# A change to a kernel

A Trainium2 kernel in Tile. Each change is traced through the code before it is run; then its result is given, and at the end why.

## The inputs

From the reference program:

~~~python
D_MODEL = 1024
BATCH = 1
SEQ = 256
DEPTH = 2
GRID_W = 64
CTX_LEN = 256
N_MIXERS = 3
CHUNK = 64
EPS = 1e-6
ALPHA = (2 * DEPTH) ** 0.25
BETA = (8 * DEPTH) ** -0.25
M_INNER = 2 * D_MODEL
M_HEADS = 4
M_DV = M_INNER // M_HEADS
M_DQK = M_DV // 2
M_CONV = 3
A_HEADS = 8
A_QLORA = 384
A_KVLORA = 256
A_DNOPE = 128
A_DROPE = 64
A_DV = 128
ROPE_BASE = 10000.0
Q_BLOCK = 128
G_HEADS = 4
G_DK = D_MODEL // (2 * G_HEADS)
G_DV = D_MODEL // G_HEADS
G_RANK = 16
G_TAU = 16.0
FFN_DIM = 2816
FFN_CONV = 3
kernel_name = "hybrid_mlstm_mla_gla_convffn_trunk"
~~~

The reference program's inputs, by name, type and shape:

~~~text
x: float32 [1, 256, 1024]
c: float32 [1, 1024]
ctx: float32 [1, 256, 1024]
c_ctx: float32 [1024]
ada_w: float32 [2, 1024, 6144]
ada_b: float32 [2, 6144]
ln_g: float32 [2, 2, 1024]
ln_b: float32 [2, 2, 1024]
ffn_w_in: float32 [2, 1024, 5632]
ffn_conv_w: float32 [2, 3, 2816]
ffn_conv_b: float32 [2, 2816]
ffn_w_out: float32 [2, 2816, 1024]
m_w_up: float32 [1, 1024, 2048]
m_conv_w: float32 [1, 3, 2048]
m_conv_b: float32 [1, 2048]
m_w_qk: float32 [1, 2048, 2048]
m_w_v: float32 [1, 2048, 2048]
m_w_gates: float32 [1, 2, 2048, 8]
m_b_gates: float32 [1, 2, 8]
m_w_og: float32 [1, 1024, 2048]
m_norm_g: float32 [1, 2048]
m_w_out: float32 [1, 2048, 1024]
a_w_dq: float32 [1, 1024, 384]
a_q_norm: float32 [1, 384]
a_w_uq: float32 [1, 384, 1536]
a_w_dkv: float32 [1, 1024, 320]
a_kv_norm: float32 [1, 256]
a_w_ukv: float32 [1, 256, 2048]
a_w_out: float32 [1, 1024, 1024]
g_w_qk: float32 [0, 1024, 1024]
g_w_v: float32 [0, 1024, 1024]
g_w_r: float32 [0, 1024, 1024]
g_w_a1: float32 [0, 2, 1024, 16]
g_w_a2: float32 [0, 2, 16, 512]
g_b_a: float32 [0, 2, 512]
g_norm_g: float32 [0, 1024]
g_w_out: float32 [0, 1024, 1024]
~~~

## The kernel

This version passes the check below. Parts that the changes do not touch are left out, as marked.

~~~python
import numpy as np
from contextlib import ExitStack
import concourse.bass as bass
import concourse.tile as tile
from concourse import mybir
F32 = mybir.dt.float32
F32R = mybir.dt.float32r
I32 = mybir.dt.int32
AF = mybir.ActivationFunctionType
ALU = mybir.AluOpType
AX = mybir.AxisListType
D = 1024
SEQ = 256
# ... lines 14 to 16 left out
GRID_W = 64
EPS = 1e-6
ALPHA = float((2 * DEPTH) ** 0.25)
F = 2816
NF = F // 128
H0 = 4
H1 = 8
DN, DR, DV = 128, 64, 128
ROPE_BASE = 10000.0
NEG = -1e30
# ... lines 27 to 33 stand in the diff
    a = w.reshape(k, 128, w.shape[1])[kt0:kt0 + nkt, :, m * 128:(m + 1) * 128]
    return a.transpose(1, 0, 2).reshape(128, nkt * 128)
def _mov(w, kt0, nkt):
    k = w.shape[0] // 128
# ... lines 38 to 47 stand in the diff
        for c in range(4):
            add(("og", s, c), 1024)
    for s in range(4):
        for c in range(8):
            add(("v", s, c), 1024)
    for c in range(2):
        add(("gates", 0, c), 1024)
    for h in range(H0):
# ... lines 56 to 89 stand in the diff
    ws = np.zeros((len(ids), 128, CW), np.float32)
    wg = i["m_w_gates"][0]
    gz = np.zeros((2 * D, 128), np.float32)
# ... lines 93 to 95 left out
    ukv = i["a_w_ukv"][0].reshape(256, H1, DN + DV)
    uq = i["a_w_uq"][0].reshape(384, H1, DN + DR)
    ukn = np.ascontiguousarray(ukv[:, :, :DN]).reshape(256, H1 * DN)
    uv = np.ascontiguousarray(ukv[:, :, DN:]).reshape(256, H1 * DV)
    uqn = np.ascontiguousarray(uq[:, :, :DN]).reshape(384, H1 * DN)
    uqr = np.ascontiguousarray(uq[:, :, DN:]).reshape(384, H1 * DR)
    qn_blocks = np.concatenate([_stat(uqn, h, 0, 3) for h in range(H1)], axis=1)
    kn_blocks = np.concatenate([_stat(ukn, h, 0, 2) for h in range(H1)], axis=1)
    dkv_s = (0, 3, 6)
    for key, (n, cols) in ids.items():
        kind, a, c = key
# ... lines 107 to 116 left out
        elif kind == "mout":
            b = _mov(i["m_w_out"][0], c, 1)
        elif kind in ("fin0", "fin1"):
            b = _stat(i["ffn_w_in"][int(kind[-1])], a + NF * c, 0, 8)
# ... lines 121 to 142 left out
    bg = np.zeros((128, 1), np.float32)
# ... lines 144 to 146 left out
    parts = {
# ... lines 148 to 153 left out
        "mng": col(i["m_norm_g"][0]), "bg": bg,
# ... lines 155 to 161 left out
    rows = SEQ // GRID_W
    row = np.repeat(np.arange(rows, dtype=np.float32), GRID_W)
    cl = np.tile(np.arange(GRID_W, dtype=np.float32), rows)
# ... lines 165 to 167 left out
    cs, sn = np.cos(ang), np.sin(ang)
    cc = np.stack([cs, cs], 2).reshape(SEQ, DR)
    ss = np.stack([-sn, sn], 2).reshape(SEQ, DR)
    rope = np.stack([np.tile(cc, (1, H1)), np.tile(ss, (1, H1))], 0).astype(np.float32)
    tok = np.concatenate([i["ctx"][0], i["x"][0]], 0)
    tokT = np.ascontiguousarray(tok.T.reshape(8, 128, T))
    arrays = {
        "ws": ws, "sm": np.ascontiguousarray(sm), "rope": np.ascontiguousarray(rope),
# ... lines 176 to 180 left out
    return arrays, off
class Stream:
    def __init__(self, k, ids, order, ws):
# ... lines 184 to 227 stand in the diff
        self.pool = es.enter_context(tc.tile_pool(name="sb", bufs=1))
        self.psp = es.enter_context(tc.tile_pool(name="ps", bufs=8, space=bass.MemoryType.PSUM))
# ... lines 230 to 238 stand in the diff
        return self.pool.tile([128, 2, 256], F32R, tag="s2", name=name, bufs=13)
    def ps(self, name="ps"):
        return self.psp.tile([128, 512], F32, tag="ps", name=name)
    def tiny(self, n, name):
        return self.pool.tile([128, n], F32, tag="tiny%d" % n, name=name, bufs=6 if n < 8 else 4 if n < 16 else 2)
    def mm3(self, out, w, x, start, stop):
        mm = self.nc.tensor.matmul
        mm(out, w[0], x[0], start=start, stop=False)
        mm(out, w[0], x[1], start=False, stop=False)
        mm(out, w[1], x[0], start=False, stop=stop)
    def split(self, hi, lo, src):
        self.nc.scalar.copy(hi, src)
        self.nc.vector.tensor_sub(lo, src, hi)
# ... lines 252 to 254 left out
    def tick(self, n=1):
        for _ in range(n):
            q = self.bg or self.bg2
# ... lines 258 to 261 left out
            except StopIteration:
                q.pop(0)
    def drain2(self):
        while self.bg2:
            self.drain()
            self.tick()
    def drain(self):
        while self.bg:
            self.tick()
    def show(self, name, ap):
        if self.dbg is not None and name in self.dbg:
# ... lines 273 to 317 left out
    def ada_group(self, g, on_pe):
# ... lines 319 to 321 left out
        for k in range(8):
# ... lines 323 to 329 left out
            for j in range(2):
# ... lines 331 to 333 left out
                else:
                    nc.vector.scalar_tensor_tensor(acc[j], w, s, acc[j], op0=ALU.mult, op1=ALU.add)
        r = self.s2("adarow")
        nc.scalar.copy(r[0:2, :], pr[0:2, :])
        f0 = 2 * g
        if acc is not None:
# ... lines 340 to 345 left out
        for n, c in enumerate((0, 1)):
            m = self.modc[0, c]
            v = m[:, f0:f0 + 2, :]
            if acc is not None:
                tv = t[:, 2 * n:2 * n + 2, :]
                nc.vector.tensor_tensor(tv, tv, self.ada_bias(0, c, f0, 2, 2), op=ALU.add)
                nc.vector.tensor_tensor(v, p3[:, 2 * n:2 * n + 2, :], tv, op=ALU.add)
            else:
                nc.vector.tensor_tensor(v, p3[:, 2 * n:2 * n + 2, :], self.ada_bias(0, c, f0, 2, 2), op=ALU.add)
    def ada_bg(self, l, c, nconds):
        nc = self.nc
        acc = [self.pool.tile([128, 1024], F32, tag="acc", name="acc", bufs=2) for _ in range(nconds)]
        for k in range(8):
            w = self.pool.tile([128, 1024], F32, tag="ar", name="ar", bufs=2)
            nc.sync.dma_start(w, self.a["ada_w"][l, k * 128:(k + 1) * 128, c * D:(c + 1) * D])
            for j in range(nconds):
                s = self.cond[:, k, j:j + 1]
                if k == 0:
                    nc.vector.tensor_scalar(acc[j], w, s, None, op0=ALU.mult)
# ... lines 365 to 370 stand in the diff
            v = self.modc[l, c][:, :, 0:nconds]
            nc.vector.tensor_tensor(v, v, self.ada_bias(l, c, 0, 8, nconds), op=ALU.add)
        else:
# ... lines 374 to 376 left out
            nc.vector.tensor_tensor(v, v, self.ada_bias(l, c, 0, 8, nconds), op=ALU.add)
            yield
# ... lines 379 to 385 left out
        yield
    def ada_all(self):
        for l, c, n in ((0, 2, 2), (0, 3, 2), (0, 4, 2), (0, 5, 2), (1, 0, 2), (1, 1, 2),
                        (1, 2, 1), (1, 3, 1), (1, 4, 1), (1, 5, 1)):
            yield from self.ada_bg(l, c, n)
    def mod_tile(self, k):
# ... lines 392 to 394 left out
        for g in range(2):
            c = 1 - g
            v = x[:, g * 256:(g + 1) * 256]
            if g == 0:
                nc.vector.tensor_scalar(v, v, sc[:, k, c:c + 1], sh[:, k, c:c + 1], op0=ALU.mult, op1=ALU.add)
# ... lines 400 to 404 left out
    def start_up(self):
        nc, st = self.nc, self.st
        self.hT = []
        self.xcd = self.dr.tile([16, 128, 512], F32, name="xcd")
        self.xm, self.xc = [], []
        w, ps, raws = [], [], []
        src = self.a["ada_w"][0]
        self.adaw, self.xT = {}, []
        for g in range(4):
            for i in range(2):
                x = self.s2("xT")
                nc.sync.dma_start(x, self.a["tokT"][2 * g + i])
                self.xT.append(x)
# ... lines 418 to 424 left out
            if g == 0:
                for m in range(NUP):
                    n, _ = st.ids["up", m, 0]
                    r = self.pool.tile([128, 1024], F32, tag="raw" if m < 3 else "ar", name="raw0",
                                       bufs=NRAW if m < 3 else 2)
                    nc.sync.dma_start(r, st.ws[n])
                    raws.append(r)
        def wsplit(m):
            if m < 3:
                t = self.pool.tile([128, 2, CW], F32R, tag="w", name="w", bufs=NB)
                h, l = t[:, 0], t[:, 1]
# ... lines 436 to 442 stand in the diff
        self.ada_group(0, PE_K[0])
        for g in range(4):
            self.mod_tile(2 * g)
# ... lines 446 to 451 left out
            for m in range(NUP):
                for k in (2 * g, 2 * g + 1):
                    c = slice(k * 128, (k + 1) * 128)
                    self.mm3(ps[m], (w[m][0][:, c], w[m][1][:, c]), (self.hT[k][:, 0], self.hT[k][:, 1]),
# ... lines 456 to 458 left out
    def conv(self, ps, w3, b, tmp, n):
# ... lines 460 to 464 left out
        nc.vector.scalar_tensor_tensor(t3[:, :, 1:256], p3[:, :, 0:255], w3[0], t3[:, :, 1:256],
                                       op0=ALU.mult, op1=ALU.add)
        nc.vector.scalar_tensor_tensor(t3[:, :, 0:255], p3[:, :, 1:256], w3[2], t3[:, :, 0:255],
                                       op0=ALU.mult, op1=ALU.add)
        nc.scalar.activation(tmp[:, :n], tmp[:, :n], AF.Silu)
    def up_evac(self, m, ps):
        mcw, mcb = self.smc("mcw"), self.smc("mcb")
        xm = self.u("xm")
        self.split(xm[:, 0], xm[:, 1], ps)
# ... lines 474 to 476 left out
        self.xm.append(xm)
    def w_up(self):
        st = self.st
        for m in range(NUP, 16):
            w = st.use(("up", m, 0))
# ... lines 482 to 488 stand in the diff
        self.nc.gpsimd.dma_start(x, self.xcd[k])
        u = self.u("xc")
        self.split(u[:, 0], u[:, 1], x)
        self.xc.append(u)
    def tokmm(self, key, s, x, evac, each=None):
        st = self.st
        nk = len(x)
        pss = [self.ps("tok") for _ in range(4)]
        for c in range(nk // 2):
            w = st.use((key, s, c))
            for kk in range(2):
                k = 2 * c + kk
# ... lines 501 to 507 stand in the diff
                each(s, c)
        for t in range(4):
            evac(s, t, pss[t])
    def w_og(self):
# ... lines 512 to 516 left out
        for s in range(4):
            self.tokmm("og", s, self.hT, evac)
        self.hT = None
    def w_v(self):
        self.vd = self.dr.tile([H0, 4, 128, 512], F32, name="vd")
        def evac(s, t, ps):
            v = self.s2("v")
            if t % 2:
                self.nc.scalar.copy(v, ps)
# ... lines 526 to 535 left out
    def gates(self):
        gp = self.ps("gates")
        for c in range(2):
            w = self.st.use(("gates", 0, c))
# ... lines 540 to 546 stand in the diff
        bg = self.smc("bg")
        zi, zf, ab = self.s2("zi"), self.s2("zf"), self.s2("ab")
        R = slice(0, 64)
        nc.scalar.activation(zi[R], gp[0:64], AF.Identity, bias=bg[0:64, 0:1], scale=1.0)
        nc.scalar.activation(zf[R], gp[64:128], AF.Identity, bias=bg[64:128, 0:1], scale=1.0)
        nc.vector.scalar_tensor_tensor(ab[R], zf[R], -1.0, zf[R], op0=ALU.mult, op1=ALU.max)
        nc.scalar.activation(ab[R], ab[R], AF.Exp, scale=-1.0)
        nc.scalar.activation(ab[R], ab[R], AF.Ln, bias=self.k1[0:64], scale=1.0)
        yield
        nc.vector.scalar_tensor_tensor(zf[R], zf[R], 0.0, ab[R], op0=ALU.min, op1=ALU.subtract)
        on, B = self.s2("on"), self.s2("B")
        nc.vector.memset(on[R], 1.0)
        def scan(o, x, op):
            nc.vector.tensor_tensor_scan(o[0:32], on[0:32], x[0:32], 0.0, op0=ALU.mult, op1=op)
            nc.vector.tensor_tensor_scan(o[32:64, 0:256][:, ::-1], on[32:64, 0:256], x[32:64, 0:256][:, ::-1],
                                         0.0, op0=ALU.mult, op1=op)
            nc.vector.tensor_tensor_scan(o[32:64, 256:512][:, ::-1], on[32:64, 0:256], x[32:64, 256:512][:, ::-1],
                                         o[32:64, 0:1], op0=ALU.mult, op1=op)
        scan(B, zf, ALU.add)
        nc.vector.tensor_sub(zi[R], zi[R], B[R])
        yield
        scan(ab, zi, ALU.max)
        nc.vector.tensor_add(B[R], B[R], ab[R])
        nc.vector.tensor_scalar(ab[R], ab[R], -1.0, None, op0=ALU.mult)
        nc.scalar.activation(B[R], B[R], AF.Exp, scale=-1.0)
        self.ad = self.dr.tile([2, 4, 512], F32, name="ad")
# ... lines 573 to 578 stand in the diff
            nc.tensor.transpose(pt[:, 256 + t * 64:256 + (t + 1) * 64], B[0:64, t * 128:(t + 1) * 128],
                                self.ident[0:64, 0:64])
        self.gcol = self.pool.tile([128, 2, 4, 64], F32, tag="s2", name="gcol", bufs=13)
        nc.vector.tensor_copy(self.gcol.rearrange("p a b c -> p (a b c)"), pt)
        yield
    def w_qk(self, h, nt):
        self.qk = getattr(self, "qk", {})
        for j in range(4):
            m = (h * 2 + j) if j < 2 else (8 + h * 2 + j - 2)
            ps = self.ps("qk")
            for c in range(2):
                w = self.st.use(("qk", m, c))
# ... lines 591 to 597 stand in the diff
            self.qk[h, j] = u
    def s_mm(self, h):
        nc = self.nc
        q = [self.qk.pop((h, 0)), self.qk.pop((h, 1))]
        kk = [self.qk.pop((h, 2)), self.qk.pop((h, 3))]
        pc = self.ps("sc")
        for jb in range(2):
            js = slice(jb * 128, (jb + 1) * 128)
            for d in range(2):
                self.mm3(pc[:, jb * 256:(jb + 1) * 256], (q[d][:, 0, js], q[d][:, 1, js]),
                         (kk[d][:, 0, 0:256], kk[d][:, 1, 0:256]), d == 0, d == 1)
        pl = []
        for jb in range(2):
            js = slice(256 + jb * 128, 256 + (jb + 1) * 128)
            p = self.ps("sl")
            for d in range(2):
                self.mm3(p, (q[d][:, 0, js], q[d][:, 1, js]), (kk[d][:, 0], kk[d][:, 1]), d == 0, d == 1)
            pl.append(p)
        S = []
        for p in [pc] + pl:
            s = self.s2("S")
            nc.scalar.activation(s, p, AF.Copy, scale=1.0 / 16.0)
            S.append(s)
        return S
    def head(self, h, S):
# ... lines 623 to 634 left out
        for g in range(3):
# ... lines 636 to 640 left out
            for i, t in enumerate(jbs):
                base = 256 * i if g == 0 else 0
                for d in range(2):
# ... lines 644 to 646 left out
                    if d == 0:
                        if t > 0:
                            spans.append((0, t * 128, aB[d]))
                        lo, hi = 0, (t + 1) * 128
                    else:
# ... lines 652 to 657 left out
                        lo, hi = {0: (0, 256), 1: (128, 256), 2: (0, 512), 3: (0, 512)}[t]
# ... lines 659 to 709 left out
    def av(self, h):
        nc = self.nc
        PT, v = self.PT, self.vh
        ts = []
        for t in range(4):
# ... lines 715 to 719 left out
            for n, (u, i, s) in enumerate(blocks):
                c = slice(i * 256 + (t % 2) * 128, i * 256 + (t % 2) * 128 + 128)
                self.mm3(ps, (u[:, 0, c], u[:, 1, c]), (v[s][:, 0], v[s][:, 1]), n == 0, n == len(blocks) - 1)
            ts.append(ps)
        for t in range(4):
            nc.vector.tensor_tensor(self.oh[t], ts[t], self.oh[t], op=ALU.mult)
# ... lines 726 to 728 left out
    def post(self, h, tt):
# ... lines 730 to 736 left out
        for t in range(4):
            nc.vector.tensor_scalar(tt[t], tt[t], ss[:, t:t + 1], None, op0=ALU.mult)
        yield
        g = self.smc("mng")
        for e in range(4):
# ... lines 742 to 747 left out
            nc.vector.scalar_tensor_tensor(u[:, 1], pt, g[:, k:k + 1], u[:, 0], op0=ALU.mult, op1=ALU.subtract)
            self.hn[k] = u
            if e % 2:
                yield
    def bcast(self, row, name):
# ... lines 753 to 759 stand in the diff
            z = self.uf("z")
            st = self.tiny(12, "st").rearrange("p (a b) -> p a b", a=2)
            for h in range(2):
                c = slice(h * 512, (h + 1) * 512)
                nc.vector.tensor_tensor(z[:, c], pss[t][h], gate[:, c], op=ALU.mult)
                nc.vector.scalar_tensor_tensor(z[:, c], xres[t][:, c], ALPHA, z[:, c], op0=ALU.mult, op1=ALU.add)
                nc.vector.bn_stats(st[:, h], z[:, c])
            mv = self.tiny(2, "mv")
            nc.vector.bn_aggr(mv, st)
# ... lines 769 to 774 stand in the diff
            nc.scalar.activation(z[:, 512:1024], z[:, 512:1024], AF.Identity, bias=nm, scale=rs)
            zs.append(z)
            yield
        self.zs = zs
    def ln_mod_cols(self, ln, l, c, cond):
# ... lines 780 to 786 left out
        nc.vector.tensor_tensor(A, g, sc, op=ALU.mult)
        nc.vector.tensor_tensor(B, b, sc, op=ALU.mult)
        nc.vector.tensor_tensor(B, B, sh, op=ALU.add)
        return A, B
    def ln_T(self, zs, A, B, dst):
        nc = self.nc
        for kp in range(4):
            pt = self.ps("zT")
            for i in range(2):
                k = kp * 2 + i
                for t in range(2):
                    nc.tensor.transpose(pt[:, i * 256 + t * 128:i * 256 + (t + 1) * 128],
                                        zs[t][:, k * 128:(k + 1) * 128], self.ident)
            tmp = self.s2("zm")
            for i in range(2):
                k = kp * 2 + i
                c = slice(i * 256, (i + 1) * 256)
                if i == 0:
                    nc.scalar.activation(tmp[:, c], pt[:, c], AF.Identity, bias=B[:, k:k + 1], scale=A[:, k:k + 1])
                else:
                    nc.vector.tensor_scalar(tmp[:, c], pt[:, c], A[:, k:k + 1], B[:, k:k + 1],
                                            op0=ALU.mult, op1=ALU.add)
                hi, lo = dst(k)
                nc.scalar.copy(hi, tmp[:, c])
                nc.vector.tensor_sub(lo, tmp[:, c], hi)
            yield
    def ln_x(self, ln, zs, g, b, dst):
        nc = self.nc
        for t in range(2):
            for h in range(2):
                c = slice(h * 512, (h + 1) * 512)
                nc.vector.tensor_tensor(zs[t][:, c], zs[t][:, c], g[:, c], op=ALU.mult)
                nc.vector.tensor_tensor(zs[t][:, c], zs[t][:, c], b[:, c], op=ALU.add)
# ... lines 820 to 843 stand in the diff
        return [[self.ps("y") for _ in range(2)] for _ in range(2)]
    def res_load(self, src, t0):
        xs = []
        for t in range(2):
            x = self.uf("xres")
            self.nc.gpsimd.dma_start(x, src[t0 + t])
            xs.append(x)
        return xs
    def ffn_in(self, l, hT, n, nt):
        nc, st = self.nc, self.st
        cw, cb = self.smc("fcw%d" % l), self.smc("fcb%d" % l)
        key = "fin%d" % l
        acts = []
        for p in range(NF):
            pss = []
            for j in range(2):
                w = st.use((key, p, j))
                ps = self.ps("fin")
                for k in range(8):
                    c = slice(k * 128, (k + 1) * 128)
# ... lines 864 to 877 stand in the diff
            self.conv(pss[0], [cw[:, j * NF + p:j * NF + p + 1] for j in range(3)], cb[:, p:p + 1], tmp, n)
            nc.vector.tensor_tensor(tmp[:, :n], tmp[:, :n], pss[1][:, :n], op=ALU.mult)
            a = self.u("act")
            nc.scalar.copy(a[:, 0, :n], tmp[:, :n])
            nc.vector.tensor_sub(a[:, 1, :n], tmp[:, :n], a[:, 0, :n])
            acts.append(a)
        return acts
    def rms(self, ps, n, dst):
        nc = self.nc
        ss = self.tiny(1, "rs")
        nc.scalar.activation(dst, ps, AF.Square, accum_out=ss)
        nc.scalar.activation(ss, ss, AF.Sqrt, bias=self.keps, scale=1.0 / n)
        nc.vector.reciprocal(ss, ss)
        nc.vector.tensor_scalar(dst, ps, ss, None, op0=ALU.mult)
    def rope_rows(self, out, src, t, n):
        nc = self.nc
        r = self.s2("rp")
        cc, ss = self.ropet[t]
        v = lambda ap: ap.rearrange("p (g two f) -> p g two f", two=2, f=16)
# ... lines 897 to 904 stand in the diff
            for k in range(8):
                w = wd[k // 3]
# ... lines 907 to 914 stand in the diff
            r = self.s2("ckr")
            self.rms(ps[:, 0:256], 256, r[:, 0:256])
            if t0 == 0:
                nc.vector.tensor_copy(r[:, 256:320], ps[:, 256:320])
            else:
                self.rope_rows(r[:, 256:320], ps[:, 256:320], t, 64)
            nc.vector.tensor_copy(r[:, 320:384], r[:, 256:320])
            out.append(r)
        g = self.smc("kvg")
        cs = slice(t0 * 128, t0 * 128 + 256)
        for k in range(3):
            pt = self.ps("ckT")
            for t in range(2):
                nc.tensor.transpose(pt[:, t * 128:(t + 1) * 128], out[t][:, k * 128:(k + 1) * 128], self.ident)
            p = pt[:, 0:256]
            if k < 2:
                u = self.ckT[k]
                nc.scalar.activation(u[:, 0, cs], p, AF.Copy, scale=g[:, k:k + 1])
                nc.vector.scalar_tensor_tensor(u[:, 1, cs], p, g[:, k:k + 1], u[:, 0, cs],
# ... lines 934 to 940 stand in the diff
            cc, ss = self.s2("cc"), self.s2("ss")
# ... lines 942 to 953 stand in the diff
            for kk in range(2):
                k = 2 * c + kk
                hi, lo = hl(k)
# ... lines 957 to 979 stand in the diff
            pt = self.ps("cqT")
            for t in range(2):
                nc.tensor.transpose(pt[:, t * 128:(t + 1) * 128], cq[t][:, k * 128:(k + 1) * 128], self.ident)
            u = self.hf("cqT")
            nc.scalar.activation(u[:, 0], pt[:, 0:256], AF.Copy, scale=g[:, k:k + 1])
# ... lines 985 to 1005 stand in the diff
            if h % 2 == 0:
                ps = self.ps("qn")
            hs = slice((h % 2) * 256, (h % 2 + 1) * 256)
            for k in range(3):
                b = h * 3 + k
# ... lines 1011 to 1017 stand in the diff
                qn.append(u)
        pss = [self.ps("qr0"), self.ps("qr1")]
        for c in range(2):
            w = st.use(("uqr", 0, c))
            for kk in range(2 - c):
                k = 2 * c + kk
# ... lines 1024 to 1030 stand in the diff
            r = self.s2("qr")
            self.rope_rows(r, pss[t], t, 512)
            qr.append(r)
        self.ropet = None
        qrT = []
        for i in range(2):
# ... lines 1037 to 1043 left out
            self.split(u[:, 0], u[:, 1], pt)
            qrT.append(u)
        scale = float((DN + DR) ** -0.5)
        krT = self.krT
        def scores(h):
            Ps = []
            for t in range(2):
                ps = self.ps("s1")
                c = slice((h % 2) * 256 + t * 128, (h % 2) * 256 + (t + 1) * 128)
                self.mm3(ps, (qn[h // 2][:, 0, c], qn[h // 2][:, 1, c]), (kn[h][:, 0], kn[h][:, 1]), True, False)
                b = h // 2
                r = slice((h % 2) * 64, (h % 2 + 1) * 64)
                c = slice((b % 2) * 256 + t * 128, (b % 2) * 256 + (t + 1) * 128)
                self.mm3(ps, (qrT[b // 2][r, 0, c], qrT[b // 2][r, 1, c]), (krT[r, 0], krT[r, 1]), False, True)
                mx, sm = self.tiny(1, "mx"), self.tiny(1, "sm1")
                nc.vector.tensor_reduce(mx, ps, axis=AX.X, op=ALU.max)
                nc.vector.tensor_scalar(mx, mx, -scale, None, op0=ALU.mult)
# ... lines 1061 to 1064 left out
                Ps.append(P)
            return Ps
        oT = []
        def attend(h, Ps):
            PT = []
            for i in range(2):
# ... lines 1071 to 1077 left out
                self.split(u[:, 0], u[:, 1], pt)
                PT.append(u)
            ps = self.ps("o1")
            for s in range(4):
                vu = v[s * 2 + h // 4]
                vc = slice((h % 4) * 128, (h % 4 + 1) * 128)
                pc = slice((s % 2) * 256, (s % 2 + 1) * 256)
                self.mm3(ps[:, 0:256], (vu[:, 0, vc], vu[:, 1, vc]), (PT[s // 2][:, 0, pc], PT[s // 2][:, 1, pc]),
                         s == 0, s == 3)
            if h % 2 == 0:
                oT.append(self.u("oT"))
            oc = slice((h % 2) * 256, (h % 2 + 1) * 256)
            self.split(oT[-1][:, 0, oc], oT[-1][:, 1, oc], ps[:, 0:256])
        pend = None
        for h in range(H1):
            Ps = scores(h)
            if pend is not None:
# ... lines 1095 to 1101 stand in the diff
    with es:
        k = K(tc, es, off, a, out, dbg)
        nc = k.nc
        ids, order = _plan()
        k.st = st = Stream(k, ids, order, a["ws"])
        k.setup()
        st.skip(NUP)
        k.start_up()
        k.w_up()
        k.bg2.append(k.ada_all())
        k.w_og()
        k.w_v()
        gp = k.gates()
# ... lines 1115 to 1117 left out
        for h in range(H0):
            gens = []
            if h == 0:
                gens.append(k.gate_chain(gp))
            if h >= 2:
                gens.append(k.post(h - 2, tt))
            if h >= 1:
                gens.append(k.head(h - 1, S))
            k.bg = gens
            k.w_qk(h, 2)
            k.drain()
# ... lines 1129 to 1132 left out
        k.xc = None
        hn = lambda i: (k.hn[i][:, 0], k.hn[i][:, 1])
        pc = k.acc4()
        k.bg = [k.post(2, tt), k.head(3, S)]
        k.outmm("mout", range(0, 8), hn, pc, 0, 16, 2)
        k.drain()
        k.v_load(3)
        tt = k.av(3)
        k.bg = [k.post(3, tt)]
        k.outmm("mout", range(8, 12), hn, pc, 0, 16, 1)
        k.drain()
        tokr = a["tok"].rearrange("(t p) d -> t p d", p=128)
        xr = k.res_load(tokr, 0)
        gate = k.bcast(k.gd[0, 2][1:2, :], "gate")
# ... lines 1147 to 1150 left out
        def after0(pss, xr, gate, g, ln, l, c, dst, xdst):
            cond = 1 - g
            A, B = k.ln_mod_cols(ln, l, c, cond)
            yield from k.ln_rows(pss, xr, gate)
            zs = k.zs
            yield from k.ln_T(zs, A, B, dst)
            if xdst is not None:
                gr = k.bcast(a["ln_g"][ln:ln + 1, :], "gr")
                br = k.bcast(a["ln_b"][ln:ln + 1, :], "br")
                yield from k.ln_x(ln, zs, gr, br, xdst)
        k.bg = [after0(pc, xr, gate, 0, 0, 0, 3, lambda i: (h0[i][:, 0, 0:256], h0[i][:, 1, 0:256]),
                       [x1d[0], x1d[1]])]
        pl = k.acc4()
        k.outmm("mout", range(16), hn, pl, 256, 16, 1, True)
        k.drain()
        k.hn = {}
        xr = k.res_load(tokr, 2)
        gate = k.bcast(k.gd[0, 2][0:1, :], "gate")
        k.bg = [after0(pl, xr, gate, 1, 0, 0, 3, lambda i: (h0[i][:, 0, 256:512], h0[i][:, 1, 256:512]),
                       [x1d[2], x1d[3]])]
        k.drain()
        for i in range(8):
            k.show("h0hi%d" % i, h0[i][:, 0])
        acts = k.ffn_in(0, lambda i: (h0[i][:, 0], h0[i][:, 1]), 512, 1)
        h0 = None
        act = lambda i: (acts[i][:, 0], acts[i][:, 1])
        pc = k.acc4()
        xr = k.res_load(x1d, 0)
        gate = k.bcast(k.gd[0, 5][1:2, :], "gate")
        k.outmm("fout0", range(NF), act, pc, 0, NF, 1)
        hc = [k.hf("hc") for _ in range(8)]
        k.bg = [after0(pc, xr, gate, 0, 1, 1, 0, lambda i: (hc[i][:, 0], hc[i][:, 1]), None)]
        pl = k.acc4()
        k.outmm("fout0", range(NF), act, pl, 256, NF, 1, True)
        k.drain()
# ... lines 1186 to 1197 stand in the diff
        xr = k.res_load(x2d, 0)
        gate = k.bcast(k.gd[1, 2][0:1, :], "gate")
        pl = k.acc4()
        k.outmm("aout", range(8), o1, pl, 0, 8, 1, True)
        oT = None
        h1 = [k.u("h1") for _ in range(8)]
        x3d = k.dr.tile([2, 128, D], F32, name="x3d")
        k.bg = [after0(pl, xr, gate, 1, 2, 1, 3, lambda i: (h1[i][:, 0, 0:256], h1[i][:, 1, 0:256]),
                       [x3d[0], x3d[1]])]
        k.drain()
        acts = k.ffn_in(1, lambda i: (h1[i][:, 0, 0:256], h1[i][:, 1, 0:256]), 256, 1)
        h1 = None
        act1 = lambda i: (acts[i][:, 0], acts[i][:, 1])
        xr = k.res_load(x3d, 0)
        gate = k.bcast(k.gd[1, 5][0:1, :], "gate")
        gr = k.bcast(a["ln_g"][3:4, :], "gr")
# ... lines 1214 to 1222 stand in the diff
    import concourse.bacc as _bacc
    from concourse.bass_utils import run_bass_kernel_spmd as _run
    inp = {n: np.asarray(v) for n, v in inputs.items()}
# ... lines 1226 to 1236 left out
~~~

## The check

Each version is built for the chip and then run in the instruction-level simulator with its race detector on. The run must end, and the outputs must be finite and agree with the reference within bounds. A version can fail by a data race, a semaphore race, a deadlock, NaN or inf, wrong values, a read of memory that it has not written, or a refusal by the build. The simulator fills memory that was never written with NaN and refuses most reads of bytes that still belong to an earlier tile. Tile gives a tile its slot at its first write; tiles of one tag take their slots in the order in which the code first writes them, while other ready work may be reordered; a deadlock over slots is found when the kernel is built. The race detector takes semaphore waits and drains, with what follows from them, as order. Queue order serves between TensorE's matmuls and transposes, except in the row-tile case below; on another engine it does not order a compute instruction's write after an earlier compute instruction's read, whatever the distance. It also counts as data races, when nothing orders them, two engines on one PSUM bank and 32-partition quadrant, reads included; two matmuls from different row tiles of one tiling mode into one bank and quadrant; and two Pool instructions in which different Q7 cores both read or both write the same 16 partitions, the cores being counted from each operand's start partition. A wait on an engine's compute instruction covers its earlier compute instructions. Most reads of SBUF or PSUM bytes last written under another tensor's name are refused, padding included.

## Change 1, to the kernel above

~~~diff
--- before.py
+++ after.py
@@ -27,7 +27,10 @@
 CW = 1024
 NB = 3
 NRAW = 3
+NU = 31
+AHEAD = 8
 NUP = 5
+TAIL = {"mout": 4, "fout0": 6, "aout": 6, "fout1": 6}
 PE_K = ((0, 1, 2, 3, 4, 5, 6, 7), (0, 2, 4, 6, 7), (0, 2, 4, 6, 7), (0, 2, 4, 6, 7))
 def _stat(w, m, kt0, nkt):
     k = w.shape[0] // 128
@@ -38,10 +41,10 @@
     return w.reshape(k, 128, w.shape[1])[kt0:kt0 + nkt].transpose(1, 0, 2).reshape(128, -1)
 def _plan():
     ids, order = {}, []
-    def add(key, cols):
+    def add(key, cols, wide=False):
         if key not in ids:
             ids[key] = (len(ids), cols)
-        order.append(key)
+        order.append((key, wide))
     for m in range(16):
         add(("up", m, 0), 1024)
     for s in range(4):
@@ -56,34 +59,34 @@
         for j in range(4):
             for c in range(2):
                 add(("qk", (h * 2 + j) if j < 2 else (8 + h * 2 + j - 2), c), 1024)
-    for _ in range(2):
+    for g in range(2):
         for k in range(16):
-            add(("mout", 0, k), 1024)
+            add(("mout", 0, k), 1024, g == 1 and k >= 16 - TAIL["mout"] and k < 16 - NB)
     for p in range(NF):
         add(("fin0", p, 0), 1024)
         add(("fin0", p, 1), 1024)
-    for _ in range(2):
+    for g in range(2):
         for k in range(NF):
-            add(("fout0", 0, k), 1024)
+            add(("fout0", 0, k), 1024, g == 1 and k >= NF - TAIL["fout0"] and k < NF - NB)
     for c, n in enumerate((3, 3, 2)):
-        add(("dkv", 0, c), n * 320)
+        add(("dkv", 0, c), n * 320, True)
+    for c in range(2):
+        add(("ukn", 0, c), 1024, True)
+    for c in range(2):
+        add(("uv", 0, c), 1024, True)
     for c in range(4):
         add(("dq", 0, c), 768)
-    for c in range(2):
-        add(("ukn", 0, c), 1024)
-    for c in range(2):
-        add(("uv", 0, c), 1024)
     for c in range(3):
         add(("uqn", 0, c), 1024)
     for c, n in enumerate((2, 1)):
         add(("uqr", 0, c), n * 512)
     for k in range(8):
-        add(("aout", 0, k), 1024)
+        add(("aout", 0, k), 1024, 8 - TAIL["aout"] <= k < 8 - NB)
     for p in range(NF):
         add(("fin1", p, 0), 1024)
         add(("fin1", p, 1), 1024)
     for k in range(NF):
-        add(("fout1", 0, k), 1024)
+        add(("fout1", 0, k), 1024, NF - TAIL["fout1"] <= k < NF - NB)
     return ids, order
 def _pack(i):
     ids, _ = _plan()
@@ -184,44 +187,48 @@
         self.k, self.ids, self.order, self.ws = k, ids, order, ws
         self.n = len(order)
         self.nl = self.ns = self.nu = 0
-        self.rel = 0
-        self.held = 0
+        self.live, self.kept = [], []
         self.raw, self.hl = {}, {}
+    def skip(self, n):
+        self.nl = self.ns = self.nu = n
     def _load(self):
         k, j = self.k, self.nl
-        n, cols = self.ids[self.order[j]]
+        n, cols = self.ids[self.order[j][0]]
         t = k.pool.tile([128, CW], F32, tag="raw", name="raw", bufs=NRAW)
         k.nc.sync.dma_start(t[:, :cols], self.ws[n, :, :cols])
         self.raw[j] = t
         self.nl += 1
     def _split(self):
         k, j = self.k, self.ns
-        _, cols = self.ids[self.order[j]]
+        key, wide = self.order[j]
+        cols = self.ids[key][1]
         while self.nl <= j:
             self._load()
         raw = self.raw.pop(j)
-        w = k.pool.tile([128, 2, CW], F32R, tag="w", name="w", bufs=NB)
-        k.nc.scalar.copy(w[:, 0, :cols], raw[:, :cols])
-        k.nc.vector.tensor_sub(w[:, 1, :cols], raw[:, :cols], w[:, 0, :cols])
-        self.hl[j] = w
+        if wide:
+            h, l = [k.pool.tile([128, CW], F32R, tag="u", name="wu", bufs=NU) for _ in range(2)]
+        else:
+            w = k.pool.tile([128, 2, CW], F32R, tag="w", name="w", bufs=NB)
+            h, l = w[:, 0], w[:, 1]
+            self.live.append(j)
+        k.nc.scalar.copy(h[:, :cols], raw[:, :cols])
+        k.nc.vector.tensor_sub(l[:, :cols], raw[:, :cols], h[:, :cols])
+        self.hl[j] = (h, l)
         self.ns += 1
         while self.nl < min(self.ns + NRAW, self.n):
             self._load()
-    def skip(self, n):
-        self.nl = self.ns = self.nu = n
     def use(self, key, hold=False):
         i = self.nu
-        assert self.order[i] == key, (self.order[i], key)
-        free = i - self.held
-        while self.ns < min(free + NB, self.n):
+        assert self.order[i][0] == key, (self.order[i], key)
+        self.live = [j for j in self.live if j >= i or j in self.kept]
+        while self.ns < self.n and self.ns < i + AHEAD and (self.order[self.ns][1] or len(self.live) < NB):
             self._split()
         self.nu += 1
         if hold:
-            self.held += 1
-        w = self.hl.pop(i)
-        return w
+            self.kept.append(i)
+        return self.hl.pop(i)
     def unhold(self):
-        self.held = 0
+        self.kept = []
 class K:
     def __init__(self, tc, es, off, a, out, dbg):
         self.tc, self.nc, self.off, self.a, self.out, self.dbg = tc, tc.nc, off, a, out, dbg
@@ -230,9 +237,9 @@
         self.dr = es.enter_context(tc.tile_pool(name="dr", bufs=1, space=bass.MemoryType.DRAM))
         self.bg, self.bg2 = [], []
     def u(self, name="u", dt=F32R):
-        return self.pool.tile([128, 2, 512], dt, tag="u", name=name, bufs=31)
+        return self.pool.tile([128, 2, 512], dt, tag="u", name=name, bufs=NU)
     def uf(self, name="uf"):
-        return self.pool.tile([128, 1024], F32, tag="u", name=name, bufs=31)
+        return self.pool.tile([128, 1024], F32, tag="u", name=name, bufs=NU)
     def s2(self, name="s2"):
         return self.pool.tile([128, 512], F32, tag="s2", name=name, bufs=13)
     def hf(self, name="hf"):
@@ -365,6 +372,7 @@
                 else:
                     nc.vector.scalar_tensor_tensor(acc[j], w, s, acc[j], op0=ALU.mult, op1=ALU.add)
             yield
+        yield
         gate = c in (2, 5)
         if not gate:
             self.ada_sum(l, c, acc, self.modc[l, c], 0, 8)
@@ -436,7 +444,7 @@
             elif m == 3:
                 h, l = [self.pool.tile([128, CW], F32R, tag="acc", name="w0", bufs=2) for _ in range(2)]
             else:
-                h, l = [self.pool.tile([128, CW], F32R, tag="u", name="w0", bufs=31) for _ in range(2)]
+                h, l = [self.pool.tile([128, CW], F32R, tag="u", name="w0", bufs=NU) for _ in range(2)]
             self.split(h, l, raws[m])
             w.append((h, l))
             ps.append(self.ps("up"))
@@ -482,7 +490,7 @@
             ps = self.ps("up")
             for k in range(8):
                 c = slice(k * 128, (k + 1) * 128)
-                self.mm3(ps, (w[:, 0, c], w[:, 1, c]), (self.hT[k][:, 0], self.hT[k][:, 1]), k == 0, k == 7)
+                self.mm3(ps, (w[0][:, c], w[1][:, c]), (self.hT[k][:, 0], self.hT[k][:, 1]), k == 0, k == 7)
             self.up_evac(m, ps)
     def xc_load(self, k):
         x = self.s2("xcr")
@@ -501,7 +509,7 @@
                 for t in range(4):
                     ts = slice(t * 128, (t + 1) * 128)
                     cs = slice(kk * 512, (kk + 1) * 512)
-                    self.mm3(pss[t], (x[k][:, 0, ts], x[k][:, 1, ts]), (w[:, 0, cs], w[:, 1, cs]),
+                    self.mm3(pss[t], (x[k][:, 0, ts], x[k][:, 1, ts]), (w[0][:, cs], w[1][:, cs]),
                              k == 0, k == nk - 1)
             self.tick()
             if each is not None:
@@ -540,7 +548,7 @@
             for kk in range(8):
                 k = 8 * c + kk
                 cs = slice(kk * 128, (kk + 1) * 128)
-                self.mm3(gp, (w[:, 0, cs], w[:, 1, cs]), (self.xc[k][:, 0], self.xc[k][:, 1]), k == 0, k == 15)
+                self.mm3(gp, (w[0][:, cs], w[1][:, cs]), (self.xc[k][:, 0], self.xc[k][:, 1]), k == 0, k == 15)
         return gp
     def gate_chain(self, gp):
         nc = self.nc
@@ -573,6 +581,8 @@
         nc.gpsimd.dma_start(self.ad[0], zi[0:4])
         nc.gpsimd.dma_start(self.ad[1], zi[32:36])
         yield
+        for _ in range(3):
+            yield
         pt = self.ps("gt")
         for t in range(4):
             nc.tensor.transpose(pt[:, t * 64:(t + 1) * 64], ab[0:64, t * 128:(t + 1) * 128], self.ident[0:64, 0:64])
@@ -591,7 +601,7 @@
                 for kk in range(8):
                     k = 8 * c + kk
                     cs = slice(kk * 128, (kk + 1) * 128)
-                    self.mm3(ps, (w[:, 0, cs], w[:, 1, cs]), (self.xc[k][:, 0], self.xc[k][:, 1]), k == 0, k == 15)
+                    self.mm3(ps, (w[0][:, cs], w[1][:, cs]), (self.xc[k][:, 0], self.xc[k][:, 1]), k == 0, k == 15)
                 self.tick(nt)
             u = self.u("qk")
             self.split(u[:, 0], u[:, 1], ps)
@@ -753,7 +763,7 @@
         t = self.uf(name)
         self.nc.gpsimd.dma_start(t, row.to_broadcast([128, D]))
         return t
-    def ln_rows(self, pss, xres, gate):
+    def ln_rows(self, pss, xres, gate, fin=None):
         nc = self.nc
         zs = []
         for t in range(2):
@@ -769,6 +779,16 @@
             rs = self.tiny(1, "rs")
             nc.scalar.activation(rs, mv[:, 1:2], AF.Sqrt, bias=self.keps, scale=1.0)
             nc.vector.reciprocal(rs, rs)
+            if fin is not None:
+                g, b, out = fin
+                for h in range(2):
+                    c = slice(h * 512, (h + 1) * 512)
+                    nc.vector.scalar_tensor_tensor(z[:, c], z[:, c], mv[:, 0:1], g[:, c],
+                                                   op0=ALU.subtract, op1=ALU.mult)
+                    nc.vector.scalar_tensor_tensor(z[:, c], z[:, c], rs, b[:, c], op0=ALU.mult, op1=ALU.add)
+                    (nc.sync if h else nc.scalar).dma_start(out[t * 128:(t + 1) * 128, c], z[:, c])
+                yield
+                continue
             nm = self.tiny(1, "nm")
             nc.vector.scalar_tensor_tensor(nm, mv[:, 0:1], -1.0, rs, op0=ALU.mult, op1=ALU.mult)
             nc.vector.tensor_scalar(z[:, 0:512], z[:, 0:512], mv[:, 0:1], rs, op0=ALU.subtract, op1=ALU.mult)
@@ -820,24 +840,25 @@
                 (nc.sync if h else nc.scalar).dma_start(dst[t][:, c], zs[t][:, c])
             yield
     def outmm(self, key, ks, act, pss, toks, nk, nt, last=False):
-        def mms(k, w, t):
+        def mms(k, w, t, h):
             hi, lo = act(k)
             ts = slice(toks + t * 128, toks + (t + 1) * 128)
-            for h in range(2):
-                cs = slice(h * 512, (h + 1) * 512)
-                self.mm3(pss[t][h], (hi[:, ts], lo[:, ts]), (w[:, 0, cs], w[:, 1, cs]), k == 0, k == nk - 1)
+            cs = slice(h * 512, (h + 1) * 512)
+            self.mm3(pss[t][h], (hi[:, ts], lo[:, ts]), (w[0][:, cs], w[1][:, cs]), k == 0, k == nk - 1)
         ks = list(ks)
-        tail = ks[-NB:] if last else []
+        tail = ks[-TAIL[key]:] if last else []
         for k in ks[:len(ks) - len(tail)]:
             w = self.st.use((key, 0, k))
             for t in range(2):
-                mms(k, w, t)
+                for h in range(2):
+                    mms(k, w, t, h)
             self.tick(nt)
         if tail:
             ws = [self.st.use((key, 0, k), hold=True) for k in tail]
             for t in range(2):
-                for k, w in zip(tail, ws):
-                    mms(k, w, t)
+                for h in range(2):
+                    for k, w in zip(tail, ws):
+                        mms(k, w, t, h)
             self.st.unhold()
             self.tick(nt)
     def acc4(self):
@@ -864,14 +885,14 @@
                     hi, lo = hT(k)
                     if n == 512 and 2 * p + j < NB:
                         continue
-                    self.mm3(ps[:, :n], (w[:, 0, c], w[:, 1, c]), (hi, lo), k == 0, k == 7)
+                    self.mm3(ps[:, :n], (w[0][:, c], w[1][:, c]), (hi, lo), k == 0, k == 7)
                 if n == 512 and 2 * p + j < NB:
                     for g in range(2):
                         gs = slice(g * 256, (g + 1) * 256)
                         for k in range(8):
                             c = slice(k * 128, (k + 1) * 128)
                             hi, lo = hT(k)
-                            self.mm3(ps[:, gs], (w[:, 0, c], w[:, 1, c]), (hi[:, gs], lo[:, gs]), k == 0, k == 7)
+                            self.mm3(ps[:, gs], (w[0][:, c], w[1][:, c]), (hi[:, gs], lo[:, gs]), k == 0, k == 7)
                 pss.append(ps)
                 self.tick(nt)
             tmp = self.s2("fg")
@@ -897,8 +918,7 @@
         nc.vector.tensor_tensor(v(r[:, :n]), v(src)[:, :, ::-1, :], v(ss[:, :n]), op=ALU.mult)
         nc.vector.tensor_tensor(out, src, cc[:, :n], op=ALU.mult)
         nc.vector.tensor_tensor(out, out, r[:, :n], op=ALU.add)
-    def dkv(self, hT, t0, wd):
-        nc = self.nc
+    def dkv_mm(self, hT, wd):
         rows = []
         for t in range(2):
             ps = self.ps("dkv")
@@ -907,8 +927,11 @@
                 c = slice((k % 3) * 320, (k % 3 + 1) * 320)
                 hi, lo = hT(k)
                 ts = slice(t * 128, (t + 1) * 128)
-                self.mm3(ps[:, :320], (hi[:, ts], lo[:, ts]), (w[:, 0, c], w[:, 1, c]), k == 0, k == 7)
+                self.mm3(ps[:, :320], (hi[:, ts], lo[:, ts]), (w[0][:, c], w[1][:, c]), k == 0, k == 7)
             rows.append(ps)
+        return rows
+    def dkv_rows(self, rows, t0):
+        nc = self.nc
         out = []
         for t in range(2):
             ps = rows[t]
@@ -934,7 +957,43 @@
                                                op0=ALU.mult, op1=ALU.subtract)
             else:
                 self.split(self.krT[:, 0, cs], self.krT[:, 1, cs], p)
-    def mla(self, hc, hl):
+    def ukv(self, g):
+        cs = slice(g * 256, (g + 1) * 256)
+        for h in range(H1):
+            w = self.wk[h // 4]
+            if h % 2 == 0:
+                ps = self.ps("kn")
+            hs = slice((h % 2) * 256, (h % 2 + 1) * 256)
+            for k in range(2):
+                c = slice((h % 4) * 256 + k * 128, (h % 4) * 256 + (k + 1) * 128)
+                self.mm3(ps[:, hs], (w[0][:, c], w[1][:, c]), (self.ckT[k][:, 0, cs], self.ckT[k][:, 1, cs]),
+                         k == 0, k == 1)
+            u = self.kn[h]
+            self.split(u[:, 0, cs], u[:, 1, cs], ps[:, hs])
+        for t in (2 * g, 2 * g + 1):
+            ts = slice(t * 128, (t + 1) * 128)
+            for h in range(2):
+                ps = self.ps("v1")
+                c = slice(h * 512, (h + 1) * 512)
+                for k in range(2):
+                    self.mm3(ps, (self.ckT[k][:, 0, ts], self.ckT[k][:, 1, ts]),
+                             (self.wv[k][0][:, c], self.wv[k][1][:, c]), k == 0, k == 1)
+                u = self.u("v1")
+                self.split(u[:, 0], u[:, 1], ps)
+                self.v1.append(u)
+    def mla_ctx(self, hc):
+        st = self.st
+        self.ckT = [self.u("ckT0"), self.u("ckT1")]
+        self.krT = self.u("krT")
+        self.kn = [self.u("kn") for _ in range(H1)]
+        self.v1 = []
+        self.wd = [st.use(("dkv", 0, c)) for c in range(3)]
+        rows = self.dkv_mm(hc, self.wd)
+        self.dkv_rows(rows, 0)
+        self.wk = [st.use(("ukn", 0, c)) for c in range(2)]
+        self.wv = [st.use(("uv", 0, c)) for c in range(2)]
+        self.ukv(0)
+    def mla(self, hl):
         nc, st = self.nc, self.st
         self.ropet = []
         for t in range(2):
@@ -942,12 +1001,8 @@
             nc.gpsimd.dma_start(cc, self.a["rope"][0, t * 128:(t + 1) * 128, :])
             nc.gpsimd.dma_start(ss, self.a["rope"][1, t * 128:(t + 1) * 128, :])
             self.ropet.append((cc, ss))
-        self.ckT = [self.u("ckT0"), self.u("ckT1")]
-        self.krT = self.u("krT")
-        wd = [st.use(("dkv", 0, c), hold=True) for c in range(3)]
-        self.dkv(hc, 0, wd)
-        self.dkv(hl, 2, wd)
-        st.unhold()
+        rows = self.dkv_mm(hl, self.wd)
+        self.wd = None
         pss = [self.ps("dq0"), self.ps("dq1")]
         for c in range(4):
             w = st.use(("dq", 0, c))
@@ -957,23 +1012,13 @@
                 cs = slice(kk * 384, (kk + 1) * 384)
                 for t in range(2):
                     ts = slice(t * 128, (t + 1) * 128)
-                    self.mm3(pss[t][:, :384], (hi[:, ts], lo[:, ts]), (w[:, 0, cs], w[:, 1, cs]), k == 0, k == 7)
+                    self.mm3(pss[t][:, :384], (hi[:, ts], lo[:, ts]), (w[0][:, cs], w[1][:, cs]), k == 0, k == 7)
         cq = []
         for t in range(2):
             r = self.s2("cq")
             self.rms(pss[t][:, 0:384], 384, r[:, 0:384])
             cq.append(r)
-        kn = []
-        for h in range(H1):
-            if h % 4 == 0:
-                w = st.use(("ukn", 0, h // 4))
-            ps = self.ps("kn")
-            for k in range(2):
-                c = slice((h % 4) * 256 + k * 128, (h % 4) * 256 + (k + 1) * 128)
-                self.mm3(ps, (w[:, 0, c], w[:, 1, c]), (self.ckT[k][:, 0], self.ckT[k][:, 1]), k == 0, k == 1)
-            u = self.u("kn")
-            self.split(u[:, 0], u[:, 1], ps)
-            kn.append(u)
+        self.dkv_rows(rows, 2)
         g = self.smc("qng")
         cqT = []
         for k in range(3):
@@ -985,21 +1030,9 @@
             nc.vector.scalar_tensor_tensor(u[:, 1], pt[:, 0:256], g[:, k:k + 1], u[:, 0],
                                            op0=ALU.mult, op1=ALU.subtract)
             cqT.append(u)
-        wv = [st.use(("uv", 0, c), hold=True) for c in range(2)]
-        v = []
-        for t in range(4):
-            ts = slice(t * 128, (t + 1) * 128)
-            for h in range(2):
-                ps = self.ps("v1")
-                cs = slice(h * 512, (h + 1) * 512)
-                for k in range(2):
-                    self.mm3(ps, (self.ckT[k][:, 0, ts], self.ckT[k][:, 1, ts]),
-                             (wv[k][:, 0, cs], wv[k][:, 1, cs]), k == 0, k == 1)
-                u = self.u("v1")
-                self.split(u[:, 0], u[:, 1], ps)
-                v.append(u)
-        st.unhold()
-        self.ckT = None
+        self.ukv(1)
+        self.ckT = self.wk = self.wv = None
+        kn, v = self.kn, self.v1
         qn = []
         ws = {}
         for h in range(H1):
@@ -1011,7 +1044,7 @@
                 if b % 8 == 0:
                     ws = st.use(("uqn", 0, b // 8))
                 c = slice((b % 8) * 128, (b % 8 + 1) * 128)
-                self.mm3(ps[:, hs], (ws[:, 0, c], ws[:, 1, c]), (cqT[k][:, 0], cqT[k][:, 1]), k == 0, k == 2)
+                self.mm3(ps[:, hs], (ws[0][:, c], ws[1][:, c]), (cqT[k][:, 0], cqT[k][:, 1]), k == 0, k == 2)
             if h % 2:
                 u = self.u("qn")
                 self.split(u[:, 0], u[:, 1], ps)
@@ -1024,7 +1057,7 @@
                 cs = slice(kk * 512, (kk + 1) * 512)
                 for t in range(2):
                     ts = slice(t * 128, (t + 1) * 128)
-                    self.mm3(pss[t], (cqT[k][:, 0, ts], cqT[k][:, 1, ts]), (w[:, 0, cs], w[:, 1, cs]),
+                    self.mm3(pss[t], (cqT[k][:, 0, ts], cqT[k][:, 1, ts]), (w[0][:, cs], w[1][:, cs]),
                              k == 0, k == 2)
         qr = []
         for t in range(2):
@@ -1095,7 +1128,7 @@
                 attend(*pend)
             pend = (h, Ps)
         attend(*pend)
-        self.krT = None
+        self.krT = self.kn = self.v1 = None
         return oT
 def build(tc, off, a, out, dbg=None):
     es = ExitStack()
@@ -1186,12 +1219,13 @@
         acts = None
         xr = k.res_load(x1d, 2)
         gate = k.bcast(k.gd[0, 5][0:1, :], "gate")
+        k.mla_ctx(lambda i: (hc[i][:, 0], hc[i][:, 1]))
         hl = [k.u("hl") for _ in range(8)]
         x2d = k.dr.tile([2, 128, D], F32, name="x2d")
         k.bg = [after0(pl, xr, gate, 1, 1, 1, 0, lambda i: (hl[i][:, 0, 0:256], hl[i][:, 1, 0:256]),
                        [x2d[0], x2d[1]])]
         k.drain()
-        oT = k.mla(lambda i: (hc[i][:, 0], hc[i][:, 1]), lambda i: (hl[i][:, 0, 0:256], hl[i][:, 1, 0:256]))
+        oT = k.mla(lambda i: (hl[i][:, 0, 0:256], hl[i][:, 1, 0:256]))
         hc = hl = None
         o1 = lambda i: (oT[i // 2][:, 0, (i % 2) * 256:(i % 2 + 1) * 256],
                         oT[i // 2][:, 1, (i % 2) * 256:(i % 2 + 1) * 256])
@@ -1214,9 +1248,7 @@
         br = k.bcast(a["ln_b"][3:4, :], "br")
         pl = k.acc4()
         k.outmm("fout1", range(NF), act1, pl, 0, NF, 1, True)
-        k.bg = [k.ln_rows(pl, xr, gate)]
-        k.drain()
-        k.bg = [k.ln_x(3, k.zs, gr, br, [out[0:128, :], out[128:256, :]])]
+        k.bg = [k.ln_rows(pl, xr, gate, (gr, br, out))]
         k.drain()
         assert st.nu == st.n
 def kernel(**inputs):
~~~

### Trace

**Step 1. The diff, hunk by hunk.**
- Constants: `NU = 31`, `AHEAD = 8`, and `TAIL` sets the held tail per key.
- `_plan`: each order entry becomes `(key, wide)`. Some `mout`, `fout0`, `aout` and `fout1` tail blocks are wide, as are all of `dkv`, `ukn` and `uv`; `ukn` and `uv` move ahead of `dq`.
- `Stream`: a wide block is two `[128, CW]` F32R tiles of tag "u"; other blocks keep tag "w" with `NB` slots, counted by `live` and `kept`.
- `u`, `uf`, `start_up`: `bufs=NU`, the same 31.
- `ada_bg`, `gate_chain`: extra yields.
- Every `w[:, 0, c]` becomes `w[0][:, c]`.
- `ln_rows`: optional `fin`, which applies g and b and stores the output.
- `outmm`: tail length from `TAIL`, order t, h, k.
- `dkv` is split into `dkv_mm` and `dkv_rows`; `ukv(g)` writes half of each kn tile and four v1 tiles; `mla_ctx` runs the context half earlier.
- Driver: `k.mla_ctx` comes before the latent `after0`; the last norm uses `fin`.

**Step 2. The indexing change.** A narrow block returns `(w[:, 0], w[:, 1])`, both `[128, CW]`, so `w[0][:, c]` names the same bytes as `w[:, 0, c]`. The wide pair has the same shape and dtype. `h[:, :cols]` is written by ScalarE before VectorE reads it for the low part. Columns past `cols` are unread for dkv: 3 × 320 = 960 for the first two blocks, and 640 for the third, which holds k = 6 and 7. This closes.

**Step 3. The "w" window.** Can `use` reach its pop with block i unsplit? Take the second `fout0` pass, k = 13. `live` holds 13, 14 and 15, so the loop goes on to the wide blocks 16, 17 and 18 and stops at 19 with three live. At k = 14 block 19 is split, at 15 block 20, at 16 block 21. The tail needs 19 to 21 in "w", exactly `NB = 3`, and 16 to 18 in "u". The tail list therefore builds without a fourth "w" tile. This closes by `k < NF - NB`.

**Step 4. Early wide splits against acts.** From k = 16, `ns < i + AHEAD` admits blocks 22 and 23, and by k = 21 admits 22 to 28: dkv 3, ukn 2, uv 2. That is 14 "u" tiles first written before the tail's matmuls in code order. Live with them: 22 acts plus 6 wide tail tiles, 42 in all, over 31. Is that already a cycle? No: acts[0] to acts[15] have their last readers in the matmuls of k = 0 to 15, written earlier and independent of those splits. Once they finish, 6 acts + 6 wide + 14 = 26. The earlier `after0(pc, ...)` yields twice in `ln_rows` and four times in `ln_T`, so its xr, gate and z were consumed within the first ticks. This point closes.

**Step 5. The mout tail.** Only k = 12 is wide, two "u" tiles, split at the use of k = 9. The background `after0` has by then had nine ticks, and hn tiles 0 to 8 have had their last read. No slot cycle appears here.

**Step 6. "u" tiles through `mla_ctx`.** After the tail the acts and the six tail tiles drain. The order of first writes, with last readers, is then:
- wd 6, wk 4, wv 4: 14 tiles. `self.wd` is read again by `rows = self.dkv_mm(hl, self.wd)`, and `self.wk`, `self.wv` by `self.ukv(1)`.
- xr 2 and gate 1 from `res_load` and `bcast`: running total 17. Their readers are in `ln_rows`.
- ckT 2 and krT 1, first written by `dkv_rows(rows, 0)`: 20. ckT is read again in `ukv(1)`, krT in `scores`.
- kn 8, first written in `ukv(0)` by `self.split(u[:, 0, cs], u[:, 1, cs], ps[:, hs])`: 28. All are read by `scores`.
- v1, t = 0 and 1 with h = 0 and 1: four tiles, 32. All are read by `attend`.

Tag "u" has `NU = 31`. The fourth v1 tile finds no slot.

**Step 7. Can anything be released for it?** wd, wk, wv, ckT, krT, kn and the first three v1 tiles all have readers inside `mla`, after hl. Only xr and gate could be freed. Their readers begin with `nc.vector.tensor_tensor(z[:, c], pss[t][h], gate[:, c], op=ALU.mult)`, which is the first write of z, `self.uf("z")`, also tag "u". z comes after the fourth v1 tile in the code, and tiles of one tag are first written in that order. So v1 waits for xr or gate, they wait for z, and z waits for v1. That is a cycle.

**Step 8. Does it depend on that one tile?** Suppose xr and gate were already gone. What is left is 14 + 3 + 8 + 4 = 29, and the two z tiles fill 31. hl[0], first written in `ln_T`, then needs a slot. z is still read by all four `ln_T` rounds and by `ln_x`, and the 29 others wait for work that reads hl. With eight hl tiles the need is at least 29 + 8 = 37. A slip of one in the count cannot save it.

**Step 9. Remaining places.**
- PSUM in `mla_ctx`: pl holds 4 of 8 slots, and the two dkv tiles plus transposes, then the kn and v1 PSUM tiles of `ukv(0)`, rotate in the other four.
- Tag "s2": hc 8 plus ckr 2 is 10 of 13. In `mla`, cc and ss 4, cq 2, ckr 2, rp 2 and cqT 3 make 13, which fits.
- kn columns: `ukv(0)` and `ukv(1)` write both halves before `scores` reads all 512, so nothing unwritten is read.
- `ln_rows` with `fin`: (z − mean)·g, then ·rs + b, is the norm's affine form. Each operation has SBUF operands and [P, 1] scalars, and each DMA reads z after its write.
- PSUM accumulation: kn halves share one bank, but each group finishes both k before the next opens. The Trainium skill's PSUM page describes clearing of written-bits over a whole bank, harmful only to an open group; none is open.

**Step 10. Weighing.** The slot cycle in tag "u" lies on every schedule, since it follows from the order of first writes and the readers of wd, wk and wv. The forecast is that the build finds a deadlock over slots before any simulation. No other fault was found.

Verdict before the run: it deadlocks (chance of passing: 4 in 100).

### Result

The version deadlocked.

~~~text
DeadlockException: Deadlock detected!
Tile w_8795 (needed by I-8796, InstTensorCopy from kernel.py::214) is waiting for a slot of tag 'w' (without tag= or offset=, a tile's tag is its name) of pool 'sb' (bufs=3); all of that tag's slots are held by w_8407, w_8412, w_8417.
Tile raw_8798 (needed by I-8799, InstDMACopy from kernel.py::198) is waiting for a slot of tag 'raw' (without tag= or offset=, a tile's tag is its name) of pool 'sb' (bufs=3); all of that tag's slots are held by raw_8410, raw_8415, raw_8420.
Tile v1_8608 (needed by I-8609, InstTensorCopy from kernel.py::257) is waiting for a slot of tag 'u' of pool 'sb' (bufs=31); all of that tag's slots are held by ckT0_8396, ckT1_8397, gate_8394, kn_8399, kn_8400, kn_8401, kn_8402, kn_8403, kn_8404, kn_8405, kn_8406, krT_8398, v1_8578, v1_8588, v1_8598, wu_8276, wu_8277, wu_8282, wu_8283, wu_8288, wu_8289, wu_8294, wu_8295, wu_8300, wu_8301, wu_8306, wu_8307, wu_8312, wu_8313, xres_8390, xres_8392.
If the tiles on a line above must be live at the same time, raise bufs= for their tag or give some of them another tag.
  line 1265, in kernel: with tile.TileContext(nc) as tc:
~~~

## Trying a fix

Steps 6 and 7: v1_8608 is the fourth context v1 tile; the 31 holders are 14 wu, xres 2, gate, ckT 2, krT, kn 8 and v1 3. The lines for 'w' and 'raw' only queue behind it. The call `self.ukv(0)` must follow hl.

~~~diff
--- before.py
+++ after.py
@@ -993,5 +993,4 @@
         self.wk = [st.use(("ukn", 0, c)) for c in range(2)]
         self.wv = [st.use(("uv", 0, c)) for c in range(2)]
-        self.ukv(0)
     def mla(self, hl):
         nc, st = self.nc, self.st
@@ -1019,4 +1018,5 @@
             self.rms(pss[t][:, 0:384], 384, r[:, 0:384])
             cq.append(r)
+        self.ukv(0)
         self.dkv_rows(rows, 2)
         g = self.smc("qng")
~~~

Across `after0`, 14 weight tiles, ckT and krT make 17; z, hl, gr and br bring 29, once xr and gate are read. In `mla`, kn and v1 wait only for wd and hl, whose readers need neither. The later peak is kn 8, v1 8, qn 4, krT, wide aout 6 and qrT 2, or 29, plus likely two PT tiles: 31. That count and the unsimulated rest are the risk. Chance of passing: 82 in 100.

The patched version passed the check.

The run confirms that the patch cures the slot cycle; it was not run on a chip. Given up is the context kn and v1 work ahead of the latent `after0`; the context `dkv` and the wide blocks stay early. "must follow hl" is too strong: raising `bufs=` or giving some of the tiles another tag, which the message offers, could also end the wait if SBUF has room; neither was run. "wait only for wd and hl" is enough by count: two free slots, six of wd and eight of hl are the 16 that kn and v1 take; z, gr and br may free theirs too. The peak of 31 was not measured, and the tags of qrT and PT in it rest on lines that are left out.

## Why change 1 failed

Tile gives a slot at the first write, and one tag's first writes follow code order; a tile is therefore stuck when every slot it could take is freed only by work that needs a later tile of that tag. Here the fourth v1 tile could get a slot soonest from xr or gate, whose reader first writes z, a later tile. Before the change dkv, ukn and uv used tag "w", and kn and v1 were first written in `mla`, after z had been written and xr and gate could be released.

On a chip. The build stops while the instructions are being ordered, so no program exists and nothing reaches a chip.

The trace in hindsight. Steps 6 and 7 decided it, and both hold. The result settles the doubt over releasing xr and gate: they are still held when the build stops. Step 8's further shortage was not run, since the build stopped earlier. Step 9's "s2" count in `mla` was not tested in the failing version; the patched version passes with the context `dkv_mm` and `dkv_rows` still ahead of `after0`, but with `self.ukv(0)` in `mla`, so it does not test the PSUM tiles of `ukv(0)` in the earlier place.

To carry over. When work that leaves long-lived tiles is moved ahead of a phase that first-writes tiles of the same tag, add up the tag's holders at each first write; where they fill its slots, check that some holder can be freed without a tile first-written later under that tag.
